# A change to a kernel

A Trainium2 kernel in raw Bass. Each change is traced through the code before it is run; then its result is given, and at the end why.

## The inputs

From the reference program:

~~~python
D_MODEL = 1024
BATCH = 1
SEQ = 128
DEPTH = 2
DEC_BATCH = 1
DEC_SEQ = 256
PAST_LEN = 128
GRID_W = 64
N_RG = (DEPTH + 1) // 2
N_GLA = DEPTH // 2
N_ADA = 6
EPS = 1e-6
D_RNN = D_MODEL
CONV_W = 4
CONV_LEFT = 2
RG_BLOCKS = 16
RG_BW = D_RNN // RG_BLOCKS
RG_C = 8.0
GLA_HEADS = 4
GLA_DK = D_MODEL // 2 // GLA_HEADS
GLA_DV = D_MODEL // GLA_HEADS
GLA_QK = GLA_HEADS * GLA_DK
GLA_V = GLA_HEADS * GLA_DV
GLA_RANK = 16
GLA_TAU = 16.0
GLA_CHUNK = 64
GLA_IN = 2 * GLA_QK + 2 * GLA_V + 2 * GLA_RANK
PEER_HEADS = 8
PEER_NKEYS = 128
PEER_N = PEER_NKEYS * PEER_NKEYS
PEER_DKEY = 256
PEER_HALF = PEER_DKEY // 2
PEER_TOPK = 16
PEER_BLOCK = 128
kernel_name = 'hybrid_rglru_gla_peer_diffusion_step'
~~~

The reference program's inputs, by name, type and shape:

~~~text
x_prompt: float32 [1, 128, 1024]
x_sample: float32 [1, 256, 1024]
state_rglru: float32 [1, 1, 2, 1024]
state_gla: float32 [1, 1, 2, 4, 128, 256]
c: float32 [1, 1024]
c_ctx: float32 [1024]
norm1_g: float32 [2, 1024]
norm2_g: float32 [2, 1024]
ada_w: float32 [2, 1024, 6144]
ada_b: float32 [2, 6144]
peer_wq: float32 [2, 1024, 2048]
peer_k1: float32 [2, 8, 128, 128]
peer_k2: float32 [2, 8, 128, 128]
peer_u: float32 [2, 16384, 1024]
peer_v: float32 [2, 16384, 1024]
rg_w_in: float32 [1, 1024, 2048]
rg_conv_w: float32 [1, 4, 1024]
rg_conv_b: float32 [1, 1024]
rg_wa: float32 [1, 2, 16, 64, 64]
rg_ba: float32 [1, 2, 1024]
rg_wi: float32 [1, 2, 16, 64, 64]
rg_bi: float32 [1, 2, 1024]
rg_lambda: float32 [1, 2, 1024]
rg_w_out: float32 [1, 1024, 1024]
gla_w_in: float32 [1, 1024, 3104]
gla_w_alpha: float32 [1, 2, 16, 512]
gla_b_alpha: float32 [1, 2, 512]
gla_norm_g: float32 [1, 1024]
gla_w_out: float32 [1, 1024, 1024]
final_norm_g: float32 [1024]
~~~

## The kernel

This version passes the check below. Parts that the changes do not touch are left out, as marked.

~~~python
from contextlib import ExitStack
import concourse.bass as bass
from concourse import mybir
P = 128
D = 1024
C = D // P
TP, TS = 128, 256
T = TP + TS
NT = T // P
DEPTH = 2
NMOD = 6
GRID_W = 64
# ... lines 13 to 20 left out
HEADS, DK, DV = 4, 128, 256
CH = 64
NCH = T // CH
RANK = 16
TAU = 16.0
# ... lines 26 to 32 stand in the diff
NEG = -3.0e38
F32 = mybir.dt.float32
U32 = mybir.dt.uint32
# ... lines 36 to 42 left out
_ada = iter(range(8, 48))
# ... lines 44 to 52 left out
TURN = [SLOT[:k].count(SLOT[k]) for k in range(len(SEQ))]
BEFORE = [max([i for i in range(k) if SLOT[i] == SLOT[k]], default=None) for k in range(len(SEQ))]
BLOCKS = []
# ... lines 56 to 61 stand in the diff
        self.nt, self.nch = n // P, n // CH
        self.G = 512 // n
        self.ng = C // self.G
        self.steps = 3 if w else 2
        heads = range(HEADS)
        uses = [("t", i, "V", self.G) for i in range(self.ng)] + [("n", 0, "A", 1), ("z", 0, "V", 1)]
        uses += [("l", i, "A", self.G) for i in range(self.ng)] + [("q", i, "A", 1) for i in range(self.ng)]
        uses += [("v", i, "V", 1) for i in heads] + [("g", i, "A", 1) for i in range(self.ng)]
        uses += [("kt", i, "A", 1) for i in range(2 * self.nt)] + [("at", i, "V", 1) for i in range(self.nt)]
        plan = ["u0", "o0", "u1", "m0", "o1", "u2", "m1", "o2", "u3", "m2", "o3", "m3"]
        for step in plan:
            h = int(step[1])
            if step[0] == "u":
                uses += [("u", (h, i), "V", 1) for i in range(2 * self.steps)]
            else:
                uses += [(step[0], h, "A", 2 if step[0] == "o" else 1)]
        uses += [("w", i, "V", self.G) for i in range(self.ng)] + [("n", 1, "A", 1)]
        uses += [("x", i, "A", 1) for i in range(2 * self.nt)]
        end = [("T", i, "V", self.G) for i in range(self.ng)] + [("n", 2, "A", 1)]
        self.bank, self.k, self.by, self.at, self.back = {}, {}, {}, {}, {}
        count, last = {"A": 0, "V": 0}, {}
        for k, (name, i, eng, incs) in enumerate(uses + end):
# ... lines 84 to 87 left out
            self.back[key] = last.get(b)
            count[eng] += incs
            last[b] = (eng, count[eng])
            if k == len(uses) - 1:
                self.mixed = dict(count)
        self.stages = [("wal", 0), ("acc", 0)] + [("t", i) for i in range(self.ng)] + [("n", 0), ("n1", 0), ("n2", 0), ("z", 0)]
# ... lines 94 to 101 left out
        self.final = [("acc", 1)] + [("T", i) for i in range(self.ng)] + [("n", 2), ("y", 0)]
# ... lines 103 to 105 left out
ON = {"PE": ("t", "n", "z", "l", "q", "v", "g", "kt", "at", "u", "o", "m", "w", "x", "T"),
      "ACT": ("wal", "acc", "t", "w", "T", "n", "n2", "l", "ls", "q", "e", "g", "kt", "o", "m", "x"),
      "DVE": ("wal", "t", "T", "w", "n1", "z", "cs", "v", "k3", "at", "u", "m", "y")}
# ... lines 109 to 147 stand in the diff
        table[slot].append(next(todo[turn]))
    return table
ACT_SLOTS, DVE_SLOTS = 18, 20
QUERY_AT = {JOINT: 0, 1: PH, 0: 2 * PH}
# ... lines 152 to 155 left out
        self.eng, self.sem, self.n = eng, sem, 0
# ... lines 157 to 164 left out
def build(nc, x_t, pos_t, vecs, ident_d, mask_d, iota_d, keys_t, ada_w, peer_wq, peer_u, peer_v, rg_w_in,
          rg_wa, rg_wi, rg_w_out, gla_w_in, w_alpha, state_gla, gla_w_out, y_t, st_rg, st_gla):
    ctx = ExitStack()
    with ctx:
# ... lines 169 to 171 left out
        def sem(name):
            if name not in sems:
                sems[name] = ctx.enter_context(nc.semaphore(name))
            return sems[name]
# ... lines 176 to 178 left out
        ident = sb("ident", [P, P])
# ... lines 180 to 193 left out
        def part(at, size):
            return big[:, at:at + size]
        def chunks(a):
            return a.rearrange("p (c t) -> p c t", c=C)
        slab = [part(31936 + i * C * SW, C * SW).rearrange("p (c n) -> p c n", c=C) for i in range(SLABS + 2)]
        hT, gate_br = chunks(part(0, C * T)), chunks(part(3072, C * T))
        xpad = chunks(part(6144, C * WPAD))
        xr = chunks(part(9264, C * WX))
        g_a = [chunks(part(12360, C * WX)), chunks(part(21648, C * WX))]
        g_i = [chunks(part(15456, C * WX)), chunks(part(24744, C * WX))]
        g_b = [chunks(part(18552, C * WX)), chunks(part(6144, C * WX))]
        sq, xn = chunks(part(21648, C * T)), chunks(part(18552, C * T))
        bd_flat = part(27840, 4 * C * P)
        bd = bd_flat.rearrange("p (k c m) -> p k c m", k=4, c=C)
        pos_buf = part(3072, C * TS)
        ada_rows = small[:, 0:512]
# ... lines 210 to 215 stand in the diff
             B[8][:, D:2 * D], part(20480, D)]
        xtok0 = part(20480, 3 * D)
        hP0 = chunks(part(25088, C * T))
        PROMPT.xtok = [xtok0[:, 0:D], Q[3]]
        SAMPLE.xtok = [xtok0[:, D:3 * D], B[3]]
        PROMPT.hP, SAMPLE.hP = chunks(Q[2]), chunks(B[0])
        pkeys = [part(28160, 2048), B[4]]
        wq = {JOINT: part(30208, 2048), 1: B[5], 0: B[5]}
        qT = {JOINT: [part(32256 + T * i, T) for i in range(2)], 1: [B[1][:, i * TS:(i + 1) * TS] for i in range(2)],
              0: [Q[6][:, i * TP:(i + 1) * TP] for i in range(2)]}
        def score_slots(a, nt):
            return [[a[:, (2 * s + half) * nt * NK:(2 * s + half + 1) * nt * NK].rearrange("p (t k) -> p t k", t=nt)
                     for half in range(2)] for s in range(2)]
        scores_at = {JOINT: score_slots(part(23552, 1536), NT), 1: score_slots(B[1][:, 512:1536], 2),
# ... lines 230 to 250 left out
        SAMPLE.wal, PROMPT.wal = (a[0:2 * RANK, 0:D].rearrange("r (d k) -> r d k", d=2) for a in (B[7], Q[3]))
        SAMPLE.xacc, PROMPT.xacc = [SAMPLE.xtok[0], SAMPLE.xtok[1]], [PROMPT.xtok[0], PROMPT.xtok[1]]
        diag = [sb(f"diag{i}", [P, P]) for i in range(DS)]
# ... lines 254 to 273 left out
        wts = [sb(f"wts{i}", [P, TOPK]) for i in range(3)]
# ... lines 275 to 277 left out
        psum = ctx.enter_context(nc.psum_tensor("psum", [P, 8 * 512], F32))
        bank = [psum[:, i * 512:(i + 1) * 512] for i in range(8)]
        acc = [psum[:, t * D:(t + 1) * D] for t in range(NT)]
        acc_banks = [(0, 1), (2, 3, 4, 5)]
# ... lines 282 to 288 stand in the diff
        glab_in = [sem(f"glab_in{i}") for i in range(2)]
        SEG = [(0, TP), (TP, T)]
        LOADS = []
        for todo in STAGES["PE"]:
            for w, name, i in todo:
# ... lines 294 to 305 left out
        def _(sp):
# ... lines 307 to 326 left out
            def mixer_slab(k):
                w, name, i, m = GLAB[k]
                src, n = (gla_w_out[0], m - 12) if m >= 12 else (gla_w_in[0, :, 0:3 * D], m)
                if k >= 2:
                    uw, uname, ui, um = GLAB[k - 2]
                    sp.wait_ge(sem(STREAMS[uw].tag + "mm"), STREAMS[uw].k[uname, ui] + 1)
# ... lines 333 to 367 left out
        def _(pool):
# ... lines 369 to 374 left out
            def first_table(g, j):
                n = g * TOPK + j
                if j == 0:
                    layer, h, t = BLOCKS[g]
                    if t == 0:
                        pool.wait_ge(sem("idx_p"), PH * layer + h + 1)
                    else:
                        pool.wait_ge(sem("idx_s"), 2 * PH * layer + 2 * h + t)
                if n >= US:
                    pool.wait_ge(u_free, n - US + 1)
                pool.indirect_dma_start(
                    ubuf[n % US], None, u_rows,
                    bass.IndirectOffsetOnAxis(ap=idx[kept(g)][:, j:j + 1], axis=0)).then_inc(u_in[n % US], 16)
# ... lines 388 to 394 stand in the diff
            for g in range(NBLK):
                for j in range(TOPK):
                    first_table(g, j)
# ... lines 398 to 400 left out
        def _(act):
# ... lines 402 to 409 left out
            act.dma_start(ident[:, :], ident_d).then_inc(const_in, 16)
            act.dma_start(iota16[:, :], iota_d).then_inc(const_in, 16)
            act.dma_start(wz[:, :, :], gla_w_in[0].rearrange("(c p) n -> p c n", p=P)[:, :, 3 * D:3 * D + 2 * RANK]
                          ).then_inc(sem("wz_in"), 16)
            act.wait_ge(sem("bd_zero"), 1)
            for kind, w in enumerate((rg_wa, rg_wi)):
                for d in range(2):
                    for half in range(2):
                        act.dma_start(bd[64 * half:64 * half + 64, 2 * d + kind, :, 64 * half:64 * half + 64],
                                      w[0, d].rearrange("(c two) i j -> two i c j", two=2)[half]).then_inc(bd_in, 16)
            link(act.activation(lamv[:, 0, :], vec[:, V_LAM:V_LAM + 2 * C], ACT.Abs))
            act.activation(lamv[:, 1, :], lamv[:, 0, :], ACT.Exp, scale=-1.0).then_inc(sem("lam_exp"), 1)
            def rows(group):
# ... lines 423 to 425 left out
                act.activation(ada_rows, bank[5 + group % 3], ACT.Copy).then_inc(sem("ada_rows"), 1)
# ... lines 427 to 430 left out
            def deviation(n):
                act.wait_ge(sem("ss_ready"), n + 1)
                act.activation(sd[:, :], bank[4][:, 0:T], ACT.Sqrt, scale=1.0 / D,
                               bias=vec[:, V_EPS:V_EPS + 1]).then_inc(sem("sd_ready"), 1)
            def modulate(n):
                act.wait_ge(sem("gs_ready"), n + 1)
                for c in range(C):
                    if c % 2 == 0:
                        act.wait_ge(sem("xn_ready"), 4 * n + c // 2 + 1)
                    for s, (a, b) in enumerate(SEG):
                        act.activation((hP0 if n else hT)[:, c, a:b], xn[:, c, a:b], ACT.Identity,
                                       scale=gs_of[0][:, n, c, s:s + 1], bias=mods_of[0][:, 3 * n * C + c, s:s + 1]
                                       ).then_inc(sem("h_ready"), 1)
            def queries(w, h):
# ... lines 445 to 447 left out
                for half in range(2):
                    act.wait_ge(sem("q_mm"), 2 * (QUERY_AT[w] + h) + half + 1)
                    act.activation(qT[w][half], bank[6 + half][:, 0:width], ACT.Copy).then_inc(sem("q_ev"), 1)
            def scores(w, h):
                nt = NT if w == JOINT else STREAMS[w].nt
                if h >= 2:
# ... lines 454 to 456 left out
                    elif w == 1:
                        act.wait_ge(sem("idx_s"), 2 * PH + 2 * (h - 1))
                    else:
                        act.wait_ge(sem("idx_p"), PH + h - 1)
                for half in range(2):
                    act.wait_ge(sem("s_mm"), 2 * (QUERY_AT[w] + h) + half + 1)
                    act.activation(scores_at[w][h % 2][half],
                                   bank[6 + half][:, 0:nt * NK].rearrange("p (t k) -> p t k", k=NK), ACT.Copy
                                   ).then_inc(sem("s_ev"), 1)
            def mixer(w, name, i):
                s = STREAMS[w]
                mm, ea, ed = sem(s.tag + "mm"), sem(s.tag + "ea"), sem(s.tag + "ed")
# ... lines 469 to 475 left out
                if name == "wal":
                    act.wait_ge(sem(s.tag + "wal_zero"), 1)
                    for d in range(2):
                        act.dma_start(s.wal[d * RANK:(d + 1) * RANK, d, :], w_alpha[0, d]).then_inc(sem(s.tag + "wal_in"), 16)
                    if w == 1:
                        act.wait_ge(sem("ada_mod"), 6)
# ... lines 482 to 488 stand in the diff
                elif name == "t":
                    square(s.sq, i, s.at["t", i])
# ... lines 491 to 494 left out
                elif name == "n":
                    act.wait_ge(mm, s.k["n", i] + 1)
                    act.activation(s.sd, out[:, 0:n], ACT.Sqrt, scale=1.0 / D, bias=vec[:, V_EPS:V_EPS + 1]
                                   ).then_inc(ea, 1)
                elif name == "n2":
                    for c in range(C):
# ... lines 501 to 506 left out
                        act.activation(dst, src, ACT.Identity, scale=gs_of[1][:, i, c, w:w + 1],
# ... lines 508 to 514 left out
                elif name == "ls":
                    act.wait_ge(ea, s.at["l", s.ng - 1] + s.G)
                    link(act.activation(s.labs, s.la, ACT.Abs))
                    link(act.activation(s.labs, s.labs, ACT.Exp, scale=-1.0))
                    act.activation(s.labs, s.labs, ACT.Ln, bias=1.0).then_inc(sem(s.tag + "ln"), 1)
                elif name == "q":
                    act.wait_ge(mm, s.k["q", i] + 1)
                    act.activation(s.qk[:, i * 512:(i + 1) * 512], out, ACT.Copy,
                                   scale=DK ** -0.5 if i < s.ng // 2 else 1.0).then_inc(ea, 1)
                elif name == "e":
                    act.wait_ge(sem(s.tag + "bc"), 2)
                    act.activation(s.la, s.bc, ACT.Exp, scale=1.0 / TAU).then_inc(sem(s.tag + "e"), 1)
                    act.activation(s.kin, s.bc, ACT.Exp, scale=-1.0 / TAU).then_inc(sem(s.tag + "e"), 1)
                    act.wait_ge(sem(s.tag + "dd"), 2)
                    act.activation(s.labs, s.labs, ACT.Exp, scale=1.0 / TAU).then_inc(sem(s.tag + "e"), 1)
                    for d in range(2):
                        last = CH - 1 if d == 0 else 0
                        half = HEADS * n
                        act.activation(s.gdec[:, d * HEADS * s.nch:(d + 1) * HEADS * s.nch],
                                       s.bc[:, d * half:(d + 1) * half].rearrange("p (n i) -> p n i", i=CH)[:, :, last],
                                       ACT.Exp, scale=1.0 / TAU).then_inc(sem(s.tag + "e"), 1)
# ... lines 536 to 541 left out
                elif name == "kt":
                    act.wait_ge(mm, s.k["kt", i] + 1)
                    act.wait_ge(sem(s.tag + "k3"), 6)
                    act.activation(s.kst_tok[:, i // s.nt, i % s.nt, :], out, ACT.Copy).then_inc(ea, 1)
                elif name == "o":
# ... lines 547 to 550 left out
                    act.activation(s.oT[:, 2 * i:2 * i + 2, :], out[:, 0:2 * n].rearrange("p (v t) -> p v t", v=2),
                                   ACT.Copy).then_inc(ea, 1)
# ... lines 553 to 556 left out
                elif name == "m":
# ... lines 558 to 560 left out
                    act.activation(s.sd, out[:, 0:n], ACT.Sqrt, scale=1.0 / DV, bias=vec[:, V_EPS:V_EPS + 1]
                                   ).then_inc(ea, 1)
                elif name == "x":
                    act.wait_ge(mm, s.k["x", i] + 1)
                    act.activation(s.xtok[1][:, i * 512:(i + 1) * 512], out, ACT.Copy).then_inc(ea, 1)
# ... lines 566 to 573 left out
            def rows_of(g):
                r, slot = kept(g), ACT_SLOTS * g
                layer, h, t = BLOCKS[g]
                if t == 0:
                    act.wait_ge(sem("idx_p"), PH * layer + h + 1)
                else:
                    act.wait_ge(sem("idx_s"), 2 * PH * layer + 2 * h + t)
# ... lines 581 to 584 left out
                act.activation(tanh[g % 2][:, :], inner[g % 2][:, :], ACT.Tanh, scale=2 * GELU_C
                               ).then_inc(sem("tanh_ready"), 1)
                stages(slot + 2)
# ... lines 588 to 597 stand in the diff
            rows(0)
            modulate(0)
            act.wait_ge(sem("xpad_zero"), 1)
            for n in range(C):
                act.wait_ge(sem("rg_in_mm"), n + 1)
                act.activation(xpad[:, n, PAD_L:PAD_L + TP], bank[n % 4][:, 0:TP], ACT.Copy)
                act.activation(xpad[:, n, S0 + PAD_L:S0 + PAD_L + TS], bank[n % 4][:, TP:T], ACT.Copy
# ... lines 605 to 618 left out
            for d in range(2):
                if d == 1:
                    act.wait_ge(sem("xr_ready"), C)
                for c in range(C):
                    act.activation(g_b[d][:, c, :], g_a[d][:, c, :], ACT.Tanh, scale=dec4[:, d * C + c:d * C + c + 1]
                                   ).then_inc(sem("rg_tanh"), 1)
                act.wait_ge(sem("rg_tanh"), C * (d + 1))
                for c in range(C):
                    act.activation(g_a[d][:, c, :], g_a[d][:, c, :], ACT.Exp, scale=ndec8[:, d * C + c:d * C + c + 1]
# ... lines 628 to 640 left out
            for g in range(6):
                act.wait_ge(sem("xt_mm"), g + 1)
                act.activation(xtok0[:, g * 512:(g + 1) * 512], bank[4 + g % 2], ACT.Copy).then_inc(sem("xt_ev"), 1)
# ... lines 644 to 650 left out
        def _(pe):
# ... lines 652 to 654 left out
            def ada_slabs(n):
                nonlocal ada_at
                for four in range(ada_at, ada_at + n, 4):
                    group = four // 8
                    out = bank[5 + group % 3]
                    if four % 8 == 0:
                        if group >= 3:
                            pe.wait_ge(sem("ada_rows"), group - 2)
                        pe.matmul(out, zrow[0:1, :], zrow[0:1, 0:1].to_broadcast([1, 512]), start=True, stop=True,
                                  skip_group_check=True)
# ... lines 665 to 703 left out
            def queries(w, h):
# ... lines 705 to 709 left out
                if w != JOINT and h == 0:
                    pe.wait_ge(sem(STREAMS[w].tag + "h"), 2 * C)
                    pe.wait_ge(sem("Sea"), SAMPLE.mixed["A"])
                    pe.wait_ge(sem("Sed"), SAMPLE.mixed["V"])
# ... lines 714 to 722 left out
            def scores(w, h):
# ... lines 724 to 726 left out
                for half in range(2):
                    pe.wait_ge(sem("q_ev"), 2 * k + half + 1)
# ... lines 729 to 733 left out
            def zero_acc(w):
                for b in acc_banks[w]:
                    pe.matmul(bank[b], zrow[0:1, :], zrow[0:1, 0:1].to_broadcast([1, 512]), start=True, stop=True,
                              skip_group_check=True)
            def mixer(w, name, i):
                s = STREAMS[w]
                mm_sem, ea, ed = sem(s.tag + "mm"), sem(s.tag + "ea"), sem(s.tag + "ed")
# ... lines 741 to 757 left out
                if name in ("t", "T"):
                    layer = name == "T"
                    pe.wait_ge(sem(s.tag + "acc"), len(acc_banks[s.w]) * (2 if layer else 1))
# ... lines 761 to 795 left out
                elif name == "kt":
                    pe.wait_ge(sem(s.tag + "k3"), 2)
                    d, t = i // s.nt, i % s.nt
                    for h in range(HEADS):
                        o = d * HEADS * n + h * n + t * P
                        mm = pe.transpose(out[:, h * P:(h + 1) * P], s.kst[:, o:o + P], ident[:, :])
                elif name == "at":
                    pe.wait_ge(sem(s.tag + "k3"), 6)
                    for odd in range(2):
                        for d in range(2):
                            for h in range(HEADS):
                                o = d * HEADS * n + h * n + i * P + odd * CH
                                mm = pe.matmul(out[odd * CH:(odd + 1) * CH, (4 * d + h) * CH:(4 * d + h + 1) * CH],
                                               s.kin[:, o:o + CH], s.qin[:, o:o + CH], start=True, stop=True,
                                               skip_group_check=True)
# ... lines 811 to 819 left out
                elif name == "o":
# ... lines 821 to 825 left out
                    for v2 in range(2):
                        vs = slice(v2 * P, (v2 + 1) * P)
                        for t in range(s.nt):
                            terms = [(t * P, P, s.vtok[:, t, i * DV + v2 * P:i * DV + (v2 + 1) * P], s.att2[:, t, i, :])]
                            for chunk in (2 * t, 2 * t + 1):
                                for d in range(2):
                                    o = d * HEADS * n + i * n + chunk * CH
                                    step = chunk - 1 if d == 0 else s.nch - 2 - chunk
                                    if step >= 0:
                                        terms.append((chunk * CH, CH, st[:, d, step, vs], s.qin[:, o:o + CH]))
                                    elif s.s0 is not None:
                                        terms.append((chunk * CH, CH, s.s0[:, d, i, vs], s.qin[:, o:o + CH]))
                            for k, (o, width, left, right) in enumerate(terms):
                                mm = pe.matmul(out[:, v2 * n + o:v2 * n + o + width], left, right, start=(k == 0),
                                               stop=(k == len(terms) - 1), skip_group_check=True)
# ... lines 841 to 844 left out
                elif name == "x":
                    if i == 0:
                        pe.wait_ge(sem(s.tag + "h"), 2 * C)
                    for j in range(4):
                        c = i % 2 * 4 + j
                        mm = pe.transpose(out[:, j * P:(j + 1) * P], s.hP[:, c, i // 2 * P:(i // 2 + 1) * P], ident[:, :])
# ... lines 851 to 857 left out
                    else:
                        mixer(w, name, i)
            def rows_of(g):
# ... lines 861 to 873 stand in the diff
            ada_slabs(4)
            for c in range(C):
                square_sum(0, c)
# ... lines 877 to 941 left out
            for g in range(NBLK):
                if g == 24:
                    pe.wait_ge(sem("Sea"), SAMPLE.mixed["A"])
                    pe.wait_ge(sem("Sed"), SAMPLE.mixed["V"])
                    zero_acc(1)
                if g == 40:
                    pe.wait_ge(sem("Pea"), PROMPT.mixed["A"])
                    pe.wait_ge(sem("Ped"), PROMPT.mixed["V"])
# ... lines 950 to 952 left out
        def _(dve):
# ... lines 954 to 968 left out
            dve.tensor_scalar(dec4[:, :], s, RG_C / 2, None, ALU.mult).then_inc(sem("dec_ready"), 1)
            dve.wait_ge(x_in, 16)
            dve.wait_ge(pos_in, 16)
            for c in range(C):
                dve.tensor_tensor(xT[:, c, TP:T], xT[:, c, TP:T], pos_buf[:, c * TS:(c + 1) * TS], ALU.add
                                  ).then_inc(sem("x_ev"), 1)
            def modulation(group):
# ... lines 976 to 978 left out
                for i in range(2):
# ... lines 980 to 982 left out
                    ins = dve.tensor_tensor(mods[:, m * C:(m + 1) * C, :].rearrange("p (s f) x -> p s f x", f=2), src,
                                            b.rearrange("p (s f) -> p s f", f=2).unsqueeze(3).to_broadcast([P, 4, 2, 2]),
                                            ALU.add)
                ins.then_inc(sem("ada_mod"), 1)
                if group % 3 != 1:
                    part = group % 3 // 2
                    dve.wait_ge(sem("ada_mod"), group + 1)
                    col = (V_N1, V_N2)[part]
                    g = vec[:, col + layer * C:col + (layer + 1) * C].unsqueeze(2).to_broadcast([P, C, 2])
                    r = (1 + 3 * part) * C
                    dve.scalar_tensor_tensor(gs_of[layer][:, part, :, :], mods[:, r:r + C, :], 1.0, g, ALU.add,
                                             ALU.mult).then_inc(sem("gs_ready"), 1)
            def norm(n):
                dve.wait_ge(sem("sd_ready"), n + 1)
                link(dve.reciprocal(rstd[:, :], sd[:, :]))
                for c in range(0, C, 2):
                    dve.tensor_tensor(xn[:, c:c + 2, :], xT[:, c:c + 2, :],
                                      rstd[:, :].unsqueeze(1).to_broadcast([P, 2, T]), ALU.mult
                                      ).then_inc(sem("xn_ready"), 1)
            def top16(two):
# ... lines 1003 to 1008 left out
                for m, (vals, room, v, i) in zip(marks, two):
                    link.need(m)
                    second.append(link.mark(dve.max(v[:, 8:16], room)))
                for m, (vals, room, v, i) in zip(second, two):
                    link.need(m)
                    last = link.mark(dve.max_index(i[:, 8:16], v[:, 8:16], room))
                return last
            def row_tops(g):
# ... lines 1017 to 1021 left out
                link.need(top16([(table[half][:, k, :], work[:, half * NK:(half + 1) * NK], v12[:, half, :],
                                  i12u[:, half, :]) for half in range(2)]))
            def choose(g):
                layer, h, t = BLOCKS[g]
                r = kept(g)
                made = link.mark(dve.tensor_tensor(cand[:, :].rearrange("p (a b) -> p a b", a=TOPK),
                                                   v12[:, 0, :].unsqueeze(2).to_broadcast([P, TOPK, TOPK]),
                                                   v12[:, 1, :].unsqueeze(1).to_broadcast([P, TOPK, TOPK]), ALU.add))
                link.mark(dve.tensor_scalar(i12[:, 0, :], i12u[:, 0, :], float(NK * layer), None, ALU.add))
                link.mark(dve.tensor_copy(i12[:, 1, :], i12u[:, 1, :]))
# ... lines 1032 to 1040 stand in the diff
                cast = link.mark(dve.tensor_copy(ab[:, :, :], abu[:, :, :]))
                dve.tensor_scalar(nmax[r][:, :], sc[r][:, 0:1], -1.0, None, ALU.mult)
                link.need(cast)
                oh = onehot[:, :].rearrange("p (h j a) -> p h j a", h=2, j=TOPK)
                link(dve.tensor_tensor(oh, ab[:, :, :].unsqueeze(3).to_broadcast([P, 2, TOPK, TOPK]),
                                       iota16[:, :].unsqueeze(1).unsqueeze(1).to_broadcast([P, 2, TOPK, TOPK]),
                                       ALU.is_equal))
# ... lines 1048 to 1054 stand in the diff
                s = STREAMS[w]
                mm, ea, ed = sem(s.tag + "mm"), sem(s.tag + "ea"), sem(s.tag + "ed")
                n, half = s.n, HEADS * s.n
                out = bank[s.bank[name, i]] if (name, i) in s.bank else None
                halves = [slice(0, half), slice(half, 2 * half)]
                def residual(first, layer, row, permuted=False):
                    for j in range(s.G):
# ... lines 1062 to 1066 left out
                        dve.scalar_tensor_tensor(x, y, mods_of[layer][:, row * C + c, w:w + 1], x, ALU.mult, ALU.add
# ... lines 1068 to 1078 left out
                elif name == "n1":
# ... lines 1080 to 1082 left out
                    for c in range(0, C, 2):
                        dve.tensor_tensor(dst[:, c:c + 2, :], xT[:, c:c + 2, s.a:s.a + n],
                                          s.rstd.unsqueeze(1).to_broadcast([P, 2, n]), ALU.mult
                                          ).then_inc(sem(s.tag + "xn"), 1)
                elif name == "y":
                    dve.wait_ge(ea, s.at["n", 2] + 1)
                    link(dve.reciprocal(s.rstd, s.sd))
                    for c in range(C):
                        dve.scalar_tensor_tensor(xT[:, c, s.a:s.a + n], xT[:, c, s.a:s.a + n],
                                                 vec[:, V_FG + c:V_FG + c + 1], s.rstd, ALU.mult, ALU.mult
# ... lines 1093 to 1096 left out
                elif name == "cs":
# ... lines 1098 to 1103 left out
                    dve.tensor_tensor_scan(s.bc[:, 0:half], s.qin[:, 0:half], s.la[:, 0:half], 0.0, ALU.mult, ALU.add
                                           ).then_inc(sem(s.tag + "bc"), 1)
                    dve.tensor_tensor_scan(s.bc[:, 2 * half - 1:half - 1:-1], s.qin[:, 2 * half - 1:half - 1:-1],
                                           s.la[:, 2 * half - 1:half - 1:-1], 0.0, ALU.mult, ALU.add
                                           ).then_inc(sem(s.tag + "bc"), 1)
                    dve.wait_ge(sem(s.tag + "bc"), 2)
                    for d in range(2):
                        b3 = s.bc[:, halves[d]].rearrange("p (n i) -> p n i", i=CH)
                        last = CH - 1 if d == 0 else 0
# ... lines 1113 to 1119 left out
                elif name == "k3":
# ... lines 1121 to 1123 left out
                    for dst, src, other in ((s.kst, s.kst, kv), (s.kin, s.kin, kv), (s.qin, s.la, qv)):
                        for d in range(2):
                            dve.tensor_tensor(dst[:, halves[d]], src[:, halves[d]], other, ALU.mult
                                              ).then_inc(sem(s.tag + "k3"), 1)
                elif name == "at":
# ... lines 1129 to 1135 left out
                    for r in (0, CH):
                        link(dve.tensor_tensor(s.att2[r:r + CH, i, :, r:r + CH],
                                               s.attm[r:r + CH, 0:256].rearrange("p (h i) -> p h i", h=HEADS),
                                               s.attm[r:r + CH, 256:512].rearrange("p (h i) -> p h i", h=HEADS), ALU.add))
                    dve.memset(flag[:, :], 0.0).then_inc(sem(s.tag + "att"), 1)
                elif name == "u":
# ... lines 1142 to 1156 left out
                    else:
# ... lines 1158 to 1164 left out
                        dve.scalar_tensor_tensor(st[:, d, step, :], prev, s.gdec[:, o:o + 1], u, ALU.mult, ALU.add
                                                 ).then_inc(ed, 1)
                elif name == "m":
# ... lines 1168 to 1171 left out
                    for v2 in range(2):
                        c = 2 * i + v2
                        marks.append(link.mark(dve.scalar_tensor_tensor(
                            s.oT[:, c, :], s.oT[:, c, :], vec[:, V_GNG + c:V_GNG + c + 1], s.rstd, ALU.mult, ALU.mult)))
                    link.need(marks[1])
                    for v2 in range(2):
# ... lines 1178 to 1188 stand in the diff
                layer, h, t = BLOCKS[g]
                slot = DVE_SLOTS * g
                x = (PROMPT if t == 0 else SAMPLE).xtok[layer]
                if t == 2:
                    x = x[:, D:2 * D]
                elif t == 1:
                    x = x[:, 0:D]
                dot, inn, r = dots[g % 2], inner[g % 2], kept(g)
                for j in range(TOPK):
                    n = g * TOPK + j
                    dve.wait_ge(u_in[n % US], 16 * (n // US + 1))
                    dve.scalar_tensor_tensor(ubuf[n % US], ubuf[n % US], 0.5, x, ALU.mult, ALU.mult,
                                             accum_out=dot[:, j:j + 1]).then_inc(u_free, 1)
# ... lines 1202 to 1204 left out
                dve.wait_ge(u_free, (g + 1) * TOPK)
                link(dve.tensor_tensor(inn[:, :], dot[:, :], dot[:, :], ALU.mult))
                link(dve.tensor_scalar(inn[:, :], inn[:, :], 4 * 0.044715, 1.0, ALU.mult, ALU.add))
                dve.tensor_tensor(inn[:, :], inn[:, :], dot[:, :], ALU.mult).then_inc(sem("inner_ready"), 1)
                stages(slot + 17)
                dve.wait_ge(sem("exp_ready"), g + 1)
                link(dve.reciprocal(rz[:, :], esum[r][:, :]))
# ... lines 1212 to 1218 stand in the diff
                if look:
                    row_tops(ahead)
                stages(slot + 19)
# ... lines 1222 to 1234 left out
            dve.memset(part(6144, C * WPAD), 0.0).then_inc(sem("xpad_zero"), 1)
            for c in range(C):
                dve.wait_ge(sem("rg_in_ev"), c + 1)
                cw = [vec[:, V_CW + c * 4 + j:V_CW + c * 4 + j + 1] for j in range(4)]
                link(dve.tensor_scalar(xr[:, c, :], xpad[:, c, 0:WX], cw[0], vec[:, V_CB + c:V_CB + c + 1], ALU.mult,
                                       ALU.add))
                for j in range(1, 4):
                    ins = dve.scalar_tensor_tensor(xr[:, c, :], xpad[:, c, j:j + WX], cw[j], xr[:, c, :], ALU.mult,
                                                   ALU.add)
# ... lines 1244 to 1248 left out
            for d in range(2):
                dve.wait_ge(sem("rg_gate_ev"), 16 * (d + 1))
                link(dve.tensor_tensor(g_i[d], g_i[d], xr, ALU.mult))
                dve.wait_ge(sem("rg_sqrt"), d + 1)
                dve.wait_ge(sem("rg_a"), C * (d + 1))
                link(dve.scalar_tensor_tensor(g_b[d], g_a[d], 1.0, g_b[d], ALU.add, ALU.mult))
                link(dve.tensor_tensor(g_b[d], g_b[d], g_i[d], ALU.mult))
                for c in range(C):
                    for s_, (a, b) in enumerate(((0, TP), (S0, WX))):
                        w_ = slice(a, b) if d == 0 else (slice(b - 1, a - 1, -1) if a else slice(b - 1, None, -1))
                        h0 = vec[:, V_H0 + d * C + c:V_H0 + d * C + c + 1] if s_ else 0.0
                        dve.tensor_tensor_scan(g_i[d][:, c, w_], g_a[d][:, c, w_], g_b[d][:, c, w_], h0, ALU.mult,
                                               ALU.add).then_inc(sem("rg_scan"), 1)
# ... lines 1262 to 1268 left out
            for c in range(0, C, 2):
                cc = slice(c, c + 2)
                link(dve.tensor_tensor(h_sum[:, cc, :], g_i[0][:, cc, :], g_i[1][:, cc, :], ALU.add))
                dve.tensor_tensor(gate_br[:, cc, 0:TP], gate_br[:, cc, 0:TP], h_sum[:, cc, 0:TP], ALU.mult
                                  ).then_inc(sem("hg_ready"), 1)
                dve.tensor_tensor(gate_br[:, cc, TP:T], gate_br[:, cc, TP:T], h_sum[:, cc, S0:WX], ALU.mult
# ... lines 1275 to 1346 left out
~~~

## The check

Each version is built for the chip and then run in the instruction-level simulator with its race detector on. The run must end, and the outputs must be finite and agree with the reference within bounds. A version can fail by a data race, a semaphore race, a deadlock, NaN or inf, wrong values, a read of memory that it has not written, or a refusal by the build. The simulator fills memory that was never written with NaN and refuses most reads of bytes that still belong to an earlier tile. The race detector takes semaphore waits and drains, with what follows from them, as order. Queue order serves between TensorE's matmuls and transposes, except in the row-tile case below; on another engine it does not order a compute instruction's write after an earlier compute instruction's read, whatever the distance. It also counts as data races, when nothing orders them, two engines on one PSUM bank and 32-partition quadrant, reads included; two matmuls from different row tiles of one tiling mode into one bank and quadrant; and two Pool instructions in which different Q7 cores both read or both write the same 16 partitions, the cores being counted from each operand's start partition. A wait on an engine's compute instruction covers its earlier compute instructions. Most reads of SBUF or PSUM bytes last written under another tensor's name are refused, padding included.

## Change 1, to the kernel above

~~~diff
--- before.py
+++ after.py
@@ -26,7 +26,13 @@
 PH, NK, TOPK = 8, 128, 16
 NEXP = NK * NK
 NB = NT * PH
-US, VS, DS = 8, 12, 8
+US, VS, DS = 8, 11, 8
+VECTOR_ROWS = (0, 2, 4, 6, 8, 10, 12, 14)
+ON_VECTOR = [TOPK * g + j for g in range(16, 24) for j in VECTOR_ROWS]
+ROW_AT, _count = [], [0, 0]
+for _n in range(TOPK * NT * PH * 2):
+    ROW_AT.append(_count[_n in ON_VECTOR])
+    _count[_n in ON_VECTOR] += 1
 RG_C = 8.0
 GELU_C = 0.7978845608028654
 AW = 3120
@@ -56,6 +62,8 @@
 for _l in range(DEPTH):
     BLOCKS += [(_l, _h, _t) for _h in range(PH) for _t in (1, 2)] + [(_l, _h, 0) for _h in range(PH)]
 NBLK = len(BLOCKS)
+def on_tensor(n):
+    return n - sum(m < n for m in ON_VECTOR)
 class Stream:
     def __init__(self, tag, w, a, n, rot, rot_end):
         self.tag, self.w, self.a, self.n = tag, w, a, n
@@ -109,39 +117,43 @@
 SPECIAL = (16, 17, 18, 19, 20, 21, 22, 23, 24, 25, 40, 41)
 AT = {
     "PE": (
-        "QQQQQQQQQQQQSSSSSSSSSSSSSSSSSSSSSSSSSSSSSSSSSSSSSSSSSSSSSSSSSSSSSSSSSSSSSSSSSSSSSQQQQQQQQPPPPPPPQPQP"
-        "PPPPPPPPPQPPQPPPPPPPPPPPPPPPPPPPPPPQQPPPPQQQQQQQQQQQQSSSSQSQQQQQPPP",
-        [0, 0, 28, 29, 60, 61, 92, 93, 124, 125, 156, 157, 256, 256, 256, 256, 260, 267, 268, 268, 268, 268, 268,
-         268, 271, 272, 274, 275, 277, 278, 281, 282, 285, 286, 295, 295, 295, 295, 295, 295, 295, 295, 295, 295,
-         295, 303, 305, 305, 305, 305, 305, 305, 305, 305, 305, 305, 305, 305, 305, 305, 305, 305, 305, 305, 305,
-         305, 305, 305, 305, 305, 305, 306, 310, 310, 313, 314, 316, 323, 323, 323, 323, 331, 332, 336, 336, 340,
-         341, 347, 348, 384, 384, 384, 392, 393, 393, 394, 402, 402, 402, 409, 409, 415, 415, 420, 429, 432, 432,
-         434, 434, 434, 434, 434, 434, 434, 435, 435, 436, 436, 437, 437, 437, 437, 438, 448, 454, 454, 454, 454,
-         455, 455, 456, 456, 457, 458, 464, 464, 465, 468, 471, 480, 480, 502, 503, 534, 535, 541, 542, 544, 545,
+        "QQQQQQQQQQQQSSSSSSSSSSSSSSSSSSSSSSSSSSSSSSSSSSSSSSSSSSSSSSSSSSSSSSSSSSSSSSSSSSSSSQQQQPQPQQQPPPPPQQPP"
+        "PPPPPQQPPPPPPPPPPPPPPPPPPPPPPPPPPPQPQPPPPQQQQQQQQQQQQSSSSQSQQQQQPPP",
+        [0, 0, 28, 29, 60, 61, 92, 93, 124, 125, 156, 157, 256, 256, 256, 256, 262, 272, 272, 272, 272, 272, 272,
+         272, 276, 276, 282, 284, 288, 288, 292, 294, 298, 302, 304, 304, 304, 304, 304, 304, 304, 304, 304, 304,
+         308, 310, 316, 316, 316, 316, 316, 316, 316, 316, 326, 326, 326, 326, 326, 326, 326, 326, 328, 328, 328,
+         328, 328, 328, 328, 336, 344, 346, 352, 352, 352, 352, 356, 368, 368, 368, 368, 368, 372, 376, 378, 384,
+         384, 384, 384, 384, 386, 389, 394, 400, 400, 402, 402, 403, 406, 414, 414, 419, 420, 428, 432, 432, 433,
+         433, 433, 433, 433, 435, 435, 436, 437, 437, 438, 438, 439, 439, 441, 441, 442, 448, 454, 454, 454, 454,
+         455, 455, 456, 456, 460, 461, 469, 469, 469, 477, 481, 486, 486, 502, 503, 534, 535, 541, 542, 544, 545,
          603, 604, 608, 608, 640, 640, 640, 640, 646, 646, 646, 662, 663, 678, 679, 768, 768, 768]),
     "ACT": (
-        "SQQQQQQQQQQQQSSSSSSSSSSSSSSSSSSSSSSSSSSSSSSSSSSSSSSSSSSSPQQQQQQQPPPPPPPPQQPPPPPPPQQPPPPPPPPQPQPPPPPQ"
+        "SQQQQQQQQQQQQSSSSSSSSSSSSSSSSSSSSSSSSSSSSSSSSSSSSSSSSSSSPQQQQPQQPQPPPPPQPQPPPQPPQPPPPPPPPPPQQPPPPPPQ"
         "QQQQQQQQQQQSSSQSSQSQQQQQPPPP",
-        [1, 1, 37, 37, 73, 73, 109, 109, 145, 145, 181, 181, 217, 289, 289, 290, 299, 300, 302, 305, 307, 307,
-         307, 307, 307, 312, 315, 316, 316, 325, 325, 331, 332, 332, 341, 341, 341, 341, 353, 353, 353, 353, 353,
-         353, 353, 354, 358, 358, 361, 364, 366, 369, 373, 373, 373, 373, 373, 379, 379, 380, 380, 392, 393, 397,
-         433, 433, 434, 442, 446, 451, 451, 451, 460, 462, 462, 462, 482, 487, 487, 496, 497, 498, 498, 499, 501,
-         501, 520, 520, 523, 523, 523, 532, 532, 532, 537, 539, 542, 550, 550, 573, 574, 609, 610, 611, 613, 613,
+        [1, 1, 37, 37, 73, 73, 109, 109, 145, 145, 181, 181, 217, 289, 289, 290, 307, 307, 307, 307, 307, 307,
+         307, 307, 307, 325, 325, 325, 325, 343, 343, 343, 343, 343, 343, 343, 343, 343, 361, 361, 379, 379, 379,
+         397, 397, 397, 397, 397, 415, 415, 415, 415, 415, 415, 415, 415, 415, 432, 432, 432, 433, 433, 433, 433,
+         434, 442, 446, 447, 449, 460, 461, 462, 462, 462, 466, 466, 487, 496, 496, 496, 496, 497, 497, 501, 503,
+         505, 520, 520, 523, 523, 524, 536, 537, 537, 549, 551, 553, 556, 556, 573, 574, 609, 610, 611, 613, 613,
          622, 685, 685, 685, 685, 721, 721, 722, 735, 735, 736, 736, 736, 753, 754, 771, 772, 789, 864, 864, 864,
          864]),
     "DVE": (
-        "STTTTTTTTSSSSSSSSSSSSSSSSSSSSSSSSSSSSSSSSSSSSSSSSSSSSSSSPTTPPPPPPPPPPPPPPPPPPPPPPPPPPPPPPPPPPTTSSSSS"
-        "PPP",
-        [0, 40, 80, 120, 160, 200, 240, 280, 318, 329, 337, 338, 338, 338, 346, 358, 358, 363, 367, 370, 378,
-         387, 397, 398, 398, 398, 398, 398, 398, 398, 398, 398, 398, 398, 398, 398, 398, 398, 398, 398, 398, 398,
-         398, 398, 398, 398, 398, 398, 398, 398, 398, 404, 407, 414, 418, 418, 418, 428, 438, 488, 497, 500, 502,
-         524, 527, 533, 537, 540, 557, 560, 560, 560, 560, 560, 560, 560, 560, 560, 560, 577, 580, 580, 580, 580,
-         580, 580, 580, 581, 590, 597, 600, 605, 617, 760, 760, 809, 817, 820, 820, 821, 958, 958, 958]),
+        "STTTTTTTTSSVVSVSVVVSVVSVVVVVVVVSSSVSSVVVVVVVSVVVVVVSSSSSVSSVSSSSVVSSVSSVVVSSSVSSSVSSVVVSSSVSSSVVVVSS"
+        "SVVSVVSVVVSVPVVTVVVVVVTPPPPPPPPPPPPPPPPPPPPPPPPPPPPPPPPPPTTSSSSSPPP",
+        [0, 40, 80, 120, 160, 200, 240, 280, 318, 329, 337, 338, 338, 338, 338, 338, 338, 338, 338, 338, 338,
+         338, 346, 358, 358, 358, 358, 358, 358, 358, 358, 363, 367, 374, 378, 378, 378, 378, 378, 378, 378, 378,
+         378, 378, 392, 398, 398, 398, 398, 398, 398, 398, 398, 398, 398, 398, 398, 398, 398, 398, 398, 405, 414,
+         417, 418, 418, 418, 418, 418, 418, 418, 418, 418, 418, 418, 418, 418, 418, 418, 418, 418, 418, 418, 437,
+         438, 438, 438, 438, 438, 438, 438, 438, 438, 438, 438, 438, 438, 438, 438, 451, 454, 458, 458, 458, 458,
+         458, 458, 458, 458, 458, 458, 472, 472, 478, 478, 478, 478, 478, 478, 478, 478, 478, 478, 497, 500, 500,
+         517, 535, 540, 540, 540, 540, 560, 560, 560, 560, 560, 560, 560, 560, 560, 563, 572, 577, 580, 580, 580,
+         580, 580, 580, 580, 586, 597, 600, 607, 620, 620, 760, 760, 809, 817, 820, 820, 821, 958, 958, 958]),
 }
 def pieces(engine, slots):
     todo = {s.tag: iter([(s.w, name, i) for name, i in s.stages + s.final if name in ON[engine]]) for s in STREAMS}
     todo["Q"] = iter([(w, name, h) for w in (JOINT, 1, 0) for h in range(2 if w == JOINT else 0, PH) for name in ("pq", "ps")])
     todo["T"] = iter([(None, "tops", g) for g in SPECIAL])
+    todo["V"] = iter([(None, "row", n) for n in ON_VECTOR])
     table = [[] for _ in range(slots)]
     turns, at = AT[engine]
     for turn, slot in zip(turns, at, strict=True):
@@ -210,6 +222,7 @@
         mask = small[:, 256:768].bitcast(U32)
         ubuf = [part(i * D, D) for i in range(US)]
         vbuf = [part((US + i) * D, D) for i in range(VS)]
+        side = part(19 * D, D)
         glab = slab[4:6]
         B = [part(21504 + 2048 * i, 2048) for i in range(9)]
         Q = [B[2][:, 0:D], B[2][:, D:2 * D], B[6][:, 0:D], B[6][:, D:2 * D], B[7][:, 0:D], B[7][:, D:2 * D], B[8][:, 0:D],
@@ -282,7 +295,7 @@
         slab_in = [sem(f"slab_in{i}") for i in range(SLABS + 2)]
         u_in = [sem(f"u_in{i}") for i in range(US)]
         v_in = [sem(f"v_in{i}") for i in range(VS)]
-        u_free, v_free = sem("u_free"), sem("v_free")
+        u_free, v_free, side_done = sem("u_free"), sem("v_free"), sem("side_done")
         (vec_in, const_in, x_in, pos_in, bd_in, gla_small_in, mask_in, s0_in) = (
             sem(n) for n in ("vec_in", "const_in", "x_in", "pos_in", "bd_in", "gla_small_in", "mask_in", "s0_in"))
         keys_in, wq_in = sem("keys_in"), sem("wq_in")
@@ -388,7 +401,7 @@
             def second_table(g, j):
                 n = g * TOPK + j
                 if n >= VS:
-                    pool.wait_ge(v_free, n - VS + 1)
+                    pool.wait_ge(side_done if n - VS in ON_VECTOR else v_free, ROW_AT[n - VS] + 1)
                 pool.indirect_dma_start(
                     vbuf[n % VS], None, v_rows,
                     bass.IndirectOffsetOnAxis(ap=idx[kept(g)][:, j:j + 1], axis=0)).then_inc(v_in[n % VS], 16)
@@ -482,7 +495,9 @@
                         act.dma_start(mask, mask_d).then_inc(mask_in, 16)
                 elif name == "acc":
                     g_end = {(1, 0): 16, (0, 0): 24, (1, 1): 40, (0, 1): 48}[w, i]
-                    act.wait_ge(v_free, g_end * TOPK)
+                    if (w, i) == (0, 0):
+                        act.wait_ge(sem("side_added"), 1)
+                    act.wait_ge(v_free, on_tensor(g_end * TOPK))
                     for k, b in enumerate(acc_banks[w]):
                         act.activation(s.xacc[i][:, k * 512:(k + 1) * 512], bank[b], ACT.Copy
                                        ).then_inc(sem(s.tag + "acc"), 1)
@@ -588,10 +603,12 @@
                 act.wait_ge(sem("w_ready"), g + 1)
                 for j in range(TOPK):
                     n = g * TOPK + j
-                    if n >= DS:
-                        act.wait_ge(v_free, n - DS + 1)
-                    act.activation(diag[n % DS][:, :], ident[:, :], ACT.Copy, scale=wts[g % 3][:, j:j + 1]
-                                   ).then_inc(sem("diag_ready"), 1)
+                    if n not in ON_VECTOR:
+                        k = ROW_AT[n]
+                        if k >= DS:
+                            act.wait_ge(v_free, k - DS + 1)
+                        act.activation(diag[k % DS][:, :], ident[:, :], ACT.Copy, scale=wts[g % 3][:, j:j + 1]
+                                       ).then_inc(sem("diag_ready"), 1)
                     stages(slot + 3 + j)
             squares(0)
             deviation(0)
@@ -861,13 +878,22 @@
                 t = BLOCKS[g][2]
                 for j in range(TOPK):
                     n = g * TOPK + j
-                    pe.wait_ge(v_in[n % VS], 16 * (n // VS + 1))
-                    pe.wait_ge(sem("diag_ready"), n + 1)
-                    for half in range(2):
-                        mm = pe.matmul(acc[t][:, half * 512:(half + 1) * 512], diag[n % DS][:, :],
-                                       vbuf[n % VS][:, half * 512:(half + 1) * 512], start=False, stop=True,
-                                       skip_group_check=True)
-                    mm.then_inc(v_free, 1)
+                    if n not in ON_VECTOR:
+                        k = ROW_AT[n]
+                        pe.wait_ge(v_in[n % VS], 16 * (n // VS + 1))
+                        pe.wait_ge(sem("diag_ready"), k + 1)
+                        for half in range(2):
+                            mm = pe.matmul(acc[t][:, half * 512:(half + 1) * 512], diag[k % DS][:, :],
+                                           vbuf[n % VS][:, half * 512:(half + 1) * 512], start=False, stop=True,
+                                           skip_group_check=True)
+                        mm.then_inc(v_free, 1)
+                    if n == 24 * TOPK - 1:
+                        pe.wait_ge(side_done, len(ON_VECTOR))
+                        for half in range(2):
+                            mm = pe.matmul(acc[0][:, half * 512:(half + 1) * 512], ident[:, :],
+                                           side[:, half * 512:(half + 1) * 512], start=False, stop=True,
+                                           skip_group_check=True)
+                        mm.then_inc(sem("side_added"), 1)
                     stages(n + 1)
             pe.wait_ge(sem("ones_set"), 2)
             pe.wait_ge(sem("cond_ready"), 1)
@@ -1032,9 +1058,10 @@
                 link.need(made)
                 if t == 0 and layer == 1:
                     dve.wait_ge(sem("w_ready"), 24)
+                    dve.wait_ge(side_done, len(ON_VECTOR))
                 elif t and g >= 4:
                     last = g - 4 if g < 16 or g >= 28 else 12 + g % 4
-                    dve.wait_ge(v_free, (last + 1) * TOPK)
+                    dve.wait_ge(v_free, on_tensor((last + 1) * TOPK))
                 link.need(top16([(cand[:, :], cand2, sc[r], posu)]))
                 link.mark(dve.tensor_scalar(abu[:, 0, :], posu[:, :], 4, None, ALU.logical_shift_right))
                 link(dve.tensor_scalar(abu[:, 1, :], posu[:, :], 15, None, ALU.bitwise_and))
@@ -1048,7 +1075,7 @@
                 link(dve.tensor_tensor(oh, oh, i12[:, :, :].unsqueeze(2).to_broadcast([P, 2, TOPK, TOPK]), ALU.mult))
                 link(dve.tensor_reduce(e12[:, :, :], oh, AX_X, ALU.add))
                 if t == 0 and layer == 1:
-                    dve.wait_ge(v_free, 24 * TOPK)
+                    dve.wait_ge(v_free, on_tensor(24 * TOPK))
                 link(dve.scalar_tensor_tensor(idx[r][:, :], e12[:, 0, :], float(NK), e12[:, 1, :], ALU.mult, ALU.add))
                 dve.memset(flag[:, :], 0.0).then_inc(sem("idx_s" if t else "idx_p"), 1)
             def mixer(w, name, i):
@@ -1178,11 +1205,23 @@
                         c = 2 * i + v2
                         ins = dve.tensor_tensor(s.oT[:, c, :], s.oT[:, c, :], s.silu[:, c, :], ALU.mult)
                     ins.then_inc(sem(s.tag + "og"), 1)
+            def second_row(n):
+                g, j, k = n // TOPK, n % TOPK, ROW_AT[n]
+                dve.wait_ge(v_in[n % VS], 16 * (n // VS + 1))
+                dve.wait_ge(sem("w_ready"), g + 1)
+                if k == 0:
+                    dve.tensor_scalar(side, vbuf[n % VS], wts[g % 3][:, j:j + 1], None, ALU.mult).then_inc(side_done, 1)
+                else:
+                    dve.wait_ge(side_done, k)
+                    dve.scalar_tensor_tensor(side, vbuf[n % VS], wts[g % 3][:, j:j + 1], side, ALU.mult, ALU.add
+                                             ).then_inc(side_done, 1)
             def stages(slot):
                 for w, name, i in STAGES["DVE"][slot]:
                     if name == "tops":
                         row_tops(i)
                         choose(i)
+                    elif name == "row":
+                        second_row(i)
                     else:
                         mixer(w, name, i)
             def rows_of(g):
@@ -1212,7 +1251,7 @@
                 link(dve.scalar_tensor_tensor(sc[r][:, :], sc[r][:, :], rz[:, 0:1], dot[:, :], ALU.mult, ALU.mult))
                 dve.wait_ge(sem("tanh_ready"), g + 1)
                 if g >= 3:
-                    dve.wait_ge(sem("diag_ready"), (g - 2) * TOPK)
+                    dve.wait_ge(sem("diag_ready"), on_tensor((g - 2) * TOPK))
                 dve.scalar_tensor_tensor(wts[g % 3][:, :], tanh[g % 2][:, :], 1.0, sc[r][:, :], ALU.add, ALU.mult
                                          ).then_inc(sem("w_ready"), 1)
                 stages(slot + 18)
~~~

### Trace

1. Hunks in order.
- Constants: VS goes from 12 to 11. ON_VECTOR takes the even j of blocks 16 to 23 (64 rows). ROW_AT numbers the rows of each kind.
- `on_tensor(n)` counts TensorE rows below n.
- AT: new turn lists; `todo["V"]` holds 64 row pieces.
- `side = part(19*D, D)` and semaphore `side_done`.
- Pool `second_table`: waits side_done or v_free through ROW_AT.
- ACT `acc`: waits side_added for (0,0), and v_free through on_tensor.
- ACT diag and PE rows: ring index k = ROW_AT[n]. PE adds `side` into banks 0,1 after n=383.
- DVE `choose` and the wts guard: converted counts. New `second_row`.

2. Numbering. 16·3·8·2 = 768 rows, 64 of them on VectorE and 704 on TensorE. Row 256 has ROW_AT 0 on the vector side; row 257 has 256 on the tensor side; row 383 has 319. on_tensor(256)=256, on_tensor(384)=320, on_tensor(640)=576, on_tensor(768)=704. The `acc` waits therefore equal the exact v_free counts after g_end blocks. The diag ring waits v_free >= k-7 for slot k%8, whose last reader is tensor row k-8, which brings v_free to k-7. Correct.

3. Space. ubuf takes 8·1024 words and vbuf 11·1024, ending at 19456. `side` covers 19456 to 20480, which is exactly the old vbuf[11], and xtok0 begins at 20480. Is anything older in those bytes unordered with the first DVE write? xn and g_b reach there, used by DVE and ACT in the first phase. By slot 338 DVE has waited on tanh_ready from ACT and on gather semaphores whose Pool instructions follow the old guards. A wait on an engine's compute instruction covers its earlier compute instructions. No other live user can exist beside the former gather buffer.

4. `side` dataflow. k=0 writes all of it with `tensor_scalar`, so nothing unwritten is read. Each k>=1 runs `dve.wait_ge(side_done, k)` first, which orders the read and rewrite. PE waits for 64 before reading. Operands are fp32 SBUF tensors starting at partition 0 plus a [P,1] scalar, legal for VectorE and free of the different-quadrant hazard the Trainium skill names under VectorE. The identity matmul with start=False accumulates like the surrounding rows, and its bank halves are 512 columns each.

5. vbuf reuse. Gather 267 waits on 256: `side_done >= 1`. Gather 271 waits on 260: side_done >= 3. Gather 268 waits on 257: v_free >= 257. The consumer waits v_in at 16·(n//11+1), which matches one gather in flight per slot.

6. wts[g%3]. Is the write at g=19 ordered after the VectorE reads of block 16? VectorE queue order does not give write-after-read. Before the write stand `link(dve.reciprocal(rz...))` and the linked sc product, both after the row reads. Waiting on these covers earlier DVE instructions, and block 17's rows also wait on side_done 8. ACT readers are covered by diag_ready >= on_tensor((g-2)·16), at g=19 on_tensor(272)=264, exactly the diags through block 16.

7. idx and sc. For layer-1 prompt blocks, idx slots were last read by gathers through row 383. `side_done` 64 and v_free 320 together cover both kinds. The sample blocks from 24 wait for block 12 and up: g=24 gives v_free 208. Both hold.

8. Turn counts. The V turns number 8 (slot 338), 8 (358), 8 (378), 8 (398), 8 (418), 8 (438), 7 at 458 plus one at 472, and 8 at 478: 64. Each is at or after 20g+18, just past that block's w_ready increment, so the own-engine wait on w_ready is satisfiable.

9. Could DVE at 338 deadlock? k=7 is row 270; its gather needs row 259 from PE. PE has row 257 after slot-256 pieces t0 to t3, then stalls at 262 on piece n until ACT reaches slot 307. ACT needs diags 256 to 263, allowed with v_free 256. DVE t2 and t3 sit between k=1 and k=3 and need only PE slot 256. So PE has passed 261, row 259 is free and k=7 proceeds. The Pool loop's lines 398 to 400 are left out; the printed part issues first_table of a block before what follows, and the two unseen body lines are not guessed at.

10. Middle trip, block 22. DVE's norm piece at 458 (before k=55) needs PE slot 368, hence row 367. Gather 367 needs row 356, k=50, which DVE has already issued. Gather 366 for k=55 needs tensor row 355. ACT slot 415 holds the prompt `wal`, which waits for the DVE memset at slot 472; DVE reaches 472 without needing ACT's tanh for block 23.

11. End, block 23. ACT's rows_of(24) waits idx_s 17, made by tops(24), placed after k=57. That needs PE queries and scores at slots 372 and 376 and ACT evacuations at slot 432, before that wait. PE row 375 needs gather 375, freed by row 364 (k=54). ACT's third piece at 432 needs PE slot 378; gather 377 needs row 366, k=55, done at 472. All are met.

12. PE then waits side_done 64 at n=383. The remaining rows k=58 to 63 need only gathers: 382 waits tensor row 371. No DVE piece before k=63 needs PE slot 384. ACT's second score piece at 433 does need 384, but DVE's rows do not need ACT there. `side_added` follows, and ACT's (0,0) copy waits on it before reading banks 0,1, so no bank conflict arises.

13. Weighing. Counts, ring indices and guards agree. The riskiest new access is the overwrite of wts[g%3] after `second_row` reads it, closed by the linked reciprocal before the write. The riskiest order is tops(24) between rows of block 23, closed by ACT's pieces at slot 432. The remaining doubt is unseen lines: the Pool loop and any unconverted v_free wait. The forecast is a pass.

Verdict before the run: it passes the check (chance of passing: 84 in 100).

### Result

The version passed the check. It also gave the right result on a Trainium2 chip.

## Why change 1 passed

A near version deadlocked:

~~~text
DeadlockException: Deadlock detected!
simulate(): machine quiescent with 33 timeline(s) still parked — deadlock:
  core 0 I-12193: parked on SemWait { wait: SyncWait { sync_type: semaphore, id: 210, ant_name: Some("Pacc"), wait_mode: sem_ge_imm, wait_value: Some(2), wait_reg: None }, receive_overhead_ns: 29 }
  core 0 I-17502: parked on SemWait { wait: SyncWait { sync_type: semaphore, id: 149, ant_name: Some("Pmm"), wait_mode: sem_ge_imm, wait_value: Some(1), wait_reg: None }, receive_overhead_ns: 7 }
[cut]
~~~

From that version to this one:

~~~diff
--- before.py
+++ after.py
@@ -28,5 +28,5 @@
 NB = NT * PH
 US, VS, DS = 8, 11, 8
-VECTOR_ROWS = (3, 6, 9, 12, 15)
+VECTOR_ROWS = (0, 2, 4, 6, 8, 10, 12, 14)
 ON_VECTOR = [TOPK * g + j for g in range(16, 24) for j in VECTOR_ROWS]
 ROW_AT, _count = [], [0, 0]
@@ -118,34 +118,35 @@
 AT = {
     "PE": (
-        "QQQQQQQQQQQQSSSSSSSSSSSSSSSSSSSSSSSSSSSSSSSSSSSSSSSSSSSSSSSSSSSSSSSSSSSSSSSSSSSSSQQQQQQQQPPPPPPPQPQP"
-        "PPPPPPPPPQPPQPPPPPPPPPPPPPPPPPQPPQPPPPPPPQQQQQQQQQQQQSSSSQSQQQQQPPP",
-        [0, 0, 28, 29, 60, 61, 92, 93, 124, 125, 156, 157, 256, 256, 256, 256, 261, 271, 271, 271, 271, 271, 271,
-         271, 275, 275, 280, 280, 284, 286, 290, 291, 296, 296, 303, 303, 303, 303, 303, 303, 303, 303, 303, 303,
-         303, 306, 307, 307, 307, 307, 307, 307, 307, 307, 307, 307, 307, 307, 307, 307, 307, 307, 307, 307, 307,
-         307, 307, 307, 307, 307, 307, 309, 315, 315, 319, 319, 322, 334, 334, 334, 334, 335, 335, 339, 341, 350,
-         351, 351, 353, 383, 383, 383, 392, 393, 393, 394, 402, 402, 402, 409, 409, 415, 415, 418, 427, 432, 432,
-         432, 432, 437, 437, 437, 437, 437, 438, 438, 439, 439, 443, 448, 453, 453, 454, 454, 455, 455, 455, 455,
-         456, 464, 470, 470, 470, 470, 471, 472, 479, 488, 490, 496, 496, 499, 500, 534, 535, 541, 542, 544, 545,
+        "QQQQQQQQQQQQSSSSSSSSSSSSSSSSSSSSSSSSSSSSSSSSSSSSSSSSSSSSSSSSSSSSSSSSSSSSSSSSSSSSSQQQQPQPQQQPPPPPQQPP"
+        "PPPPPQQPPPPPPPPPPPPPPPPPPPPPPPPPPPQPQPPPPQQQQQQQQQQQQSSSSQSQQQQQPPP",
+        [0, 0, 28, 29, 60, 61, 92, 93, 124, 125, 156, 157, 256, 256, 256, 256, 262, 272, 272, 272, 272, 272, 272,
+         272, 276, 276, 282, 284, 288, 288, 292, 294, 298, 302, 304, 304, 304, 304, 304, 304, 304, 304, 304, 304,
+         308, 310, 316, 316, 316, 316, 316, 316, 316, 316, 326, 326, 326, 326, 326, 326, 326, 326, 328, 328, 328,
+         328, 328, 328, 328, 336, 344, 346, 352, 352, 352, 352, 356, 368, 368, 368, 368, 368, 372, 376, 378, 384,
+         384, 384, 384, 384, 386, 389, 394, 400, 400, 402, 402, 403, 406, 414, 414, 419, 420, 428, 432, 432, 433,
+         433, 433, 433, 433, 435, 435, 436, 437, 437, 438, 438, 439, 439, 441, 441, 442, 448, 454, 454, 454, 454,
+         455, 455, 456, 456, 460, 461, 469, 469, 469, 477, 481, 486, 486, 502, 503, 534, 535, 541, 542, 544, 545,
          603, 604, 608, 608, 640, 640, 640, 640, 646, 646, 646, 662, 663, 678, 679, 768, 768, 768]),
     "ACT": (
-        "SQQQQQQQQQQQQSSSSSSSSSSSSSSSSSSSSSSSSSSSSSSSSSSSSSSSSSSSPQQQQQQQPPPPPPPPQQPPPPPPPQQPPPPPQQPPPPPPPPPQ"
+        "SQQQQQQQQQQQQSSSSSSSSSSSSSSSSSSSSSSSSSSSSSSSSSSSSSSSSSSSPQQQQPQQPQPPPPPQPQPPPQPPQPPPPPPPPPPQQPPPPPPQ"
         "QQQQQQQQQQQSSSQSSQSQQQQQPPPP",
-        [1, 1, 37, 37, 73, 73, 109, 109, 145, 145, 181, 181, 217, 289, 289, 290, 302, 304, 307, 307, 319, 319,
-         319, 319, 319, 319, 325, 325, 325, 340, 343, 343, 343, 343, 343, 343, 343, 343, 361, 361, 361, 361, 361,
-         361, 361, 361, 361, 361, 373, 373, 376, 379, 379, 379, 379, 379, 379, 379, 379, 397, 397, 397, 397, 409,
-         433, 433, 434, 442, 446, 451, 451, 451, 461, 462, 462, 462, 480, 487, 487, 487, 487, 499, 501, 502, 506,
-         519, 521, 521, 537, 538, 538, 539, 541, 552, 559, 559, 560, 568, 568, 570, 571, 609, 610, 611, 613, 613,
+        [1, 1, 37, 37, 73, 73, 109, 109, 145, 145, 181, 181, 217, 289, 289, 290, 307, 307, 307, 307, 307, 307,
+         307, 307, 307, 325, 325, 325, 325, 343, 343, 343, 343, 343, 343, 343, 343, 343, 361, 361, 379, 379, 379,
+         397, 397, 397, 397, 397, 415, 415, 415, 415, 415, 415, 415, 415, 415, 432, 432, 432, 433, 433, 433, 433,
+         434, 442, 446, 447, 449, 460, 461, 462, 462, 462, 466, 466, 487, 496, 496, 496, 496, 497, 497, 501, 503,
+         505, 520, 520, 523, 523, 524, 536, 537, 537, 549, 551, 553, 556, 556, 573, 574, 609, 610, 611, 613, 613,
          622, 685, 685, 685, 685, 721, 721, 722, 735, 735, 736, 736, 736, 753, 754, 771, 772, 789, 864, 864, 864,
          864]),
     "DVE": (
-        "STTTTTTTTSSSSVVVSVVSVVVVVSSSSSVVVVVSVVSVSSSSSSSVSSSSSSSSSSSSSSSSSSSSSSVSSSVVSVVSVPTVVTVVVVVVVVVVVVVP"
-        "PPPPPPPPPPPPPPPPPPPPPPPPPPPPPPPPPTTSSSSSPPP",
-        [0, 40, 80, 120, 160, 200, 240, 280, 318, 329, 337, 338, 338, 338, 338, 338, 338, 338, 338, 357, 358,
-         358, 358, 358, 358, 364, 367, 374, 378, 378, 378, 378, 378, 378, 378, 391, 398, 398, 398, 398, 398, 398,
-         398, 398, 398, 398, 398, 398, 398, 398, 398, 398, 398, 398, 398, 398, 398, 398, 398, 398, 398, 398, 398,
-         398, 398, 398, 398, 398, 398, 398, 406, 410, 410, 418, 418, 418, 418, 418, 418, 418, 418, 427, 437, 438,
-         438, 438, 438, 438, 438, 458, 458, 458, 458, 458, 478, 478, 478, 478, 478, 483, 497, 500, 502, 523, 526,
-         532, 535, 535, 554, 560, 560, 560, 560, 561, 562, 568, 577, 580, 580, 580, 580, 580, 580, 581, 597, 600,
-         600, 601, 603, 611, 620, 626, 637, 760, 760, 809, 817, 820, 820, 821, 958, 958, 958]),
+        "STTTTTTTTSSVVSVSVVVSVVSVVVVVVVVSSSVSSVVVVVVVSVVVVVVSSSSSVSSVSSSSVVSSVSSVVVSSSVSSSVSSVVVSSSVSSSVVVVSS"
+        "SVVSVVSVVVSVPVVTVVVVVVTPPPPPPPPPPPPPPPPPPPPPPPPPPPPPPPPPPTTSSSSSPPP",
+        [0, 40, 80, 120, 160, 200, 240, 280, 318, 329, 337, 338, 338, 338, 338, 338, 338, 338, 338, 338, 338,
+         338, 346, 358, 358, 358, 358, 358, 358, 358, 358, 363, 367, 374, 378, 378, 378, 378, 378, 378, 378, 378,
+         378, 378, 392, 398, 398, 398, 398, 398, 398, 398, 398, 398, 398, 398, 398, 398, 398, 398, 398, 405, 414,
+         417, 418, 418, 418, 418, 418, 418, 418, 418, 418, 418, 418, 418, 418, 418, 418, 418, 418, 418, 418, 437,
+         438, 438, 438, 438, 438, 438, 438, 438, 438, 438, 438, 438, 438, 438, 438, 451, 454, 458, 458, 458, 458,
+         458, 458, 458, 458, 458, 458, 472, 472, 478, 478, 478, 478, 478, 478, 478, 478, 478, 478, 497, 500, 500,
+         517, 535, 540, 540, 540, 540, 560, 560, 560, 560, 560, 560, 560, 560, 560, 563, 572, 577, 580, 580, 580,
+         580, 580, 580, 580, 586, 597, 600, 607, 620, 620, 760, 760, 809, 817, 820, 820, 821, 958, 958, 958]),
 }
 def pieces(engine, slots):
~~~

The tight place is the end of block 23 on the tensor engine. The accumulator copy now has `act.wait_ge(sem("side_added"), 1)`, and the only increment follows the add under `if n == 24 * TOPK - 1`, at row 383. The prompt stream's first "t" piece waits for `Pacc` to reach 2, which that copy supplies. So it must come after row 383.

`stages(n + 1)` stands after the add. In the passing table, the first P in the "PE" turns has slot 384, so it runs just after the add. The second P has 384 too.

The near version put three P pieces at slot 383. They run after row 382, one row before the add. With `VECTOR_ROWS` ending in 15, row 383 belonged to VectorE, so the last tensor row was 382. `v_free` could then reach 384 − 40 = 344, and that wait alone would have let the copy run. `side_added` could not come, because the tensor queue stood at "t" waiting for `Pacc` to reach 2: a cycle.

The message shows the `Pacc` wait with value 2. It names no engine. The `Pmm` wait for 1 is likely a consumer of the first "t" product. That the tensor queue reaches the "t" wait before the add comes from the code, and that the `Pacc` wait stayed parked comes from the message.

The trace in hindsight. The forecast was right, but the deciding edge was never tested. Step 12 says "`side_added` follows" without checking that no tensor piece before row 383 waits on `Pacc`; slot 384 closes it.

Step 11 is false in "queries and scores at slots 372 and 376": for block 24 they are 368 and 372. It is false again in "third piece at 432 needs PE slot 378": that query needs 376.

Step 12's "second score piece at 433 does need 384" holds; the first score piece there needs 378. The first piece at 433 that needs the add is the next one, the prompt `acc`.

Step 10 is false in "needs PE slot 368, hence row 367". In `uses` the layer-1 norm `("n", 1)` stands just before the four "x" uses; its turn in the "PE" table has slot 356, and 368 belongs to the "x" pieces. The norm so needs row 355, a weaker demand that leaves the conclusion standing.

Step 9 leaves the Pool loop open. The pass settles that doubt, and that of an unconverted `v_free` wait.

To carry over. When an evacuation gains a wait on an extra final add, find the add's exact place in the in-order tensor queue. Check that every scheduled piece waiting on that evacuation sits after the add, not merely after the last ordinary row.
